# A change to a kernel

A Trainium2 kernel in Tile for eight cores. Each change is traced through the code before it is run; then its result is given, and at the end why.

## The inputs

From the reference program:

~~~python
D_MODEL = 1024
BATCH = 1
SEQ = 1024
DEPTH = 1
N_Q_HEADS = 8
N_KV_HEADS = 2
HEAD_DIM = 64
Q_GROUP = N_Q_HEADS // N_KV_HEADS
ATTN_WIDTH = N_Q_HEADS * HEAD_DIM
KV_WIDTH = N_KV_HEADS * HEAD_DIM
WINDOW = 128
BLOCK = 128
N_BUCKETS = 32
MAX_DISTANCE = 128
NEG_INF = -1e30
SSM_WIDTH = D_MODEL // 2
SSM_GROUP = 16
SSM_GROUPS = SSM_WIDTH // SSM_GROUP
SSM_STATE = 64
DT_MIN = 1e-3
DT_MAX = 1e-1
N_BRANCHES = 2
D_FF = 4 * D_MODEL
IN_WIDTH = ATTN_WIDTH + 2 * KV_WIDTH + SSM_WIDTH + N_BRANCHES * D_MODEL
SPLITS = (ATTN_WIDTH, ATTN_WIDTH + KV_WIDTH, ATTN_WIDTH + 2 * KV_WIDTH,
          ATTN_WIDTH + 2 * KV_WIDTH + SSM_WIDTH, ATTN_WIDTH + 2 * KV_WIDTH + SSM_WIDTH + D_MODEL)
RMS_EPS = 1e-6
kernel_name = "hybrid_swa_sink_s5_gated_block"
_drawn_inputs = setup_float32
def setup_float32(seed: int = 0) -> dict:
    key = jax.random.key(0)
    ks = jax.random.split(key, 24)
    f32 = jnp.float32
    nrm = lambda k, shape, scale: jax.random.normal(k, shape, f32) * scale
    n_idx = jnp.arange(SSM_STATE, dtype=f32)
    return {
        "x": jax.random.normal(ks[0], (BATCH, SEQ, D_MODEL), f32),
        "norm_mix_pre": 1.0 + nrm(ks[1], (DEPTH, D_MODEL), 0.05),
        "norm_mix_post": 1.0 + nrm(ks[2], (DEPTH, D_MODEL), 0.05),
        "norm_mlp_pre": 1.0 + nrm(ks[3], (DEPTH, D_MODEL), 0.05),
        "norm_mlp_post": 1.0 + nrm(ks[4], (DEPTH, D_MODEL), 0.05),
        "w_in": nrm(ks[5], (DEPTH, D_MODEL, IN_WIDTH), D_MODEL ** -0.5),
        "rel_bias": nrm(ks[6], (N_BUCKETS, N_Q_HEADS), 0.5),
        "sinks": nrm(ks[7], (DEPTH, N_Q_HEADS), 0.5),
        "lam_re": -0.5 + nrm(ks[8], (DEPTH, SSM_GROUPS, SSM_STATE), 0.02),
        "lam_im": math.pi * n_idx + nrm(ks[9], (DEPTH, SSM_GROUPS, SSM_STATE), 0.02),
        "log_dt": jax.random.uniform(ks[10], (DEPTH, SSM_GROUPS), f32,
                                     math.log(DT_MIN), math.log(DT_MAX)),
        "b_re": nrm(ks[11], (DEPTH, SSM_GROUPS, SSM_STATE, SSM_GROUP), SSM_GROUP ** -0.5),
        "b_im": nrm(ks[12], (DEPTH, SSM_GROUPS, SSM_STATE, SSM_GROUP), SSM_GROUP ** -0.5),
        "c_re": nrm(ks[13], (DEPTH, SSM_GROUPS, SSM_GROUP, SSM_STATE), SSM_STATE ** -0.5),
        "c_im": nrm(ks[14], (DEPTH, SSM_GROUPS, SSM_GROUP, SSM_STATE), SSM_STATE ** -0.5),
        "d_skip": nrm(ks[15], (DEPTH, SSM_WIDTH), 1.0),
        "w_glu": nrm(ks[16], (DEPTH, SSM_WIDTH, SSM_WIDTH), SSM_WIDTH ** -0.5),
        "w_attn_branch": nrm(ks[17], (DEPTH, ATTN_WIDTH, D_MODEL), ATTN_WIDTH ** -0.5),
        "w_ssm_branch": nrm(ks[18], (DEPTH, SSM_WIDTH, D_MODEL), SSM_WIDTH ** -0.5),
        "w_out": nrm(ks[19], (DEPTH, D_MODEL, D_MODEL), D_MODEL ** -0.5),
        "w_ff_in": nrm(ks[20], (DEPTH, D_MODEL, D_FF), D_MODEL ** -0.5),
        "w_ff_out": nrm(ks[21], (DEPTH, D_FF, D_MODEL), D_FF ** -0.5),
    }
def setup_float32(seed=0):
    import zlib
    import numpy as np
    out = dict(_drawn_inputs(seed))
    spreads = {}
    factors = {'sinks': 23.348, 'lam_re': 64.0, 'b_re': 2.729, 'b_im': 2.8, 'c_re': 2.741, 'c_im': 2.772}
    for name, (base, spread) in spreads.items():
        noise = np.random.default_rng([zlib.crc32(name.encode()), seed]).standard_normal(out[name].shape)
        drawn = base * np.exp(spread * noise) if base else spread * noise
        out[name] = __import__('jax').numpy.asarray(drawn.astype(out[name].dtype))
    for name, factor in factors.items():
        out[name] = (out[name] * factor).astype(out[name].dtype)
    return out
def setup_inputs():
    return {k: jnp.asarray(v).astype(jnp.bfloat16) for k, v in setup_float32(0).items()}
~~~

## The kernel

This version passes the check below.

~~~python
import math
import numpy as np
import concourse.bass as bass
from concourse import mybir
from concourse.kernels.custom_comms import mesh
F32 = mybir.dt.float32
BF = mybir.dt.bfloat16
ACT = mybir.ActivationFunctionType
ALU = mybir.AluOpType
AX = mybir.AxisListType
GROUPS = [list(range(8))]
ALL = ("core_a", "core_b", "hbm")
EPS = 1e-6
NA = 34
NJ = NA + 2
NK = NJ + 128
MAGIC = 12582912.0
TAGS = {
    "oall0": "wu", "oall1": "wq", "fb": "wg0",
    "wo0": "cw1_w0", "wo1": "cw1_w1", "wo2": "cv1_w0", "wo3": "cv1_w1",
    "cv2_w0": "cv1_w0", "cv2_w1": "cv1_w1", "cw2_w0": "cw1_w0", "cw2_w1": "cw1_w1",
    "ang": "wf1", "rnd": "wf2", "o2": "bias", "trig": "wf1b",
    "x1b": "wb", "h2": "gs", "ob": "wa", "tg2": "x_halo", "zT": "x_halo", "x1t": "pr",
    "fa0": "ma", "fa1": "x_halo",
}
H2A, FT, FR = ("wu", "wq"), ("wu", "wq"), ("wab", "wsb")
def input_shard_spec():
    return {
        "w_ff_in": (None, None, ALL), "w_ff_out": (None, ALL, None),
    }
def _bf16(a):
    import ml_dtypes
    return np.asarray(a, np.float32).astype(ml_dtypes.bfloat16)
def _consts():
    ident = np.eye(128, dtype=np.float32)
    zg = np.zeros((128, 4, 240), np.float32)
    for g in range(4):
        for c in range(16):
            zg[16 * g + c, g, 112 + c] = 1.0
    zt = np.zeros((128, 8, 112), np.float32)
    for t in range(8):
        for c in range(16):
            zt[16 * t + c, t, 48 + c] = 1.0
    m = np.zeros(NK, np.float32)
    off = np.zeros((128, NK), np.float32)
    m[0:8] = m[8:16] = np.arange(7, -1, -1)
    m[16:25] = m[25:34] = np.arange(9)
    m[NA:NA + 2] = 1
    m[NJ:] = 8 * np.arange(128)
    for half, (a1, a2, q1, q2) in enumerate(((.25, .5, .25, .5), (0., .25, .5, .75))):
        r = slice(64 * half, 64 * half + 64)
        off[r, 0:8] = a1
        off[r, 8:16] = a2
        off[r, 16:25] = q1
        off[r, 25:34] = q2
        off[r, NA] = .25
    mo = np.stack([np.broadcast_to(m, (128, NK)), off], 1)
    d = 255 - np.arange(384)
    dd = np.maximum(d, 1).astype(np.float32)
    big = 16 + (np.log(dd / np.float32(16)) / np.float32(math.log(8)) * np.float32(16)).astype(np.int32)
    big = np.minimum(big, 31)
    bk = np.where(np.maximum(d, 0) < 16, np.maximum(d, 0), big)
    oh = np.zeros((33, 384), np.float32)
    ok = (d >= 0) & (d < 128)
    oh[bk[ok], np.nonzero(ok)[0]] = 1.0
    oh[32, ~ok] = -1e30
    selc = np.zeros((8, 128, 48), np.float32)
    for s in range(8):
        for g in range(4):
            for a in range(3):
                selc[s, 32 * a + 8 * g + s, 4 * a + g] = 1.0
        for k in range(16):
            selc[s, 96 + k, 12 + k] = 1.0
            selc[s, 16 * s + k, 32 + k] = 1.0
        selc[s, :, 28] = -1e30 if s == 0 else 0.0
    zsel = np.zeros((128, 240), np.float32)
    for r in range(8):
        for t in range(16):
            zsel[16 * r + t, 112 + t] = 1.0
    return ident, zg, zt, mo, oh, selc, zsel
def kernel(tc, ins, outs):
    nc = tc.nc
    ident_n, zg_n, zt_n, mo_n, oh_n, selc_n, zsel_n = _consts()
    ident_d = nc.inline_tensor(_bf16(ident_n), "c_ident")
    flip_d = nc.inline_tensor(_bf16(ident_n[::-1].copy()), "c_flip")
    zg_d = nc.inline_tensor(_bf16(zg_n.reshape(128, -1)), "c_zg")
    zt_d = nc.inline_tensor(_bf16(zt_n.reshape(128, -1)), "c_zt")
    mo_d = nc.inline_tensor(_bf16(mo_n.reshape(128, -1)), "c_mo")
    oh_d = nc.inline_tensor(_bf16(oh_n), "c_oh")
    selc_d = nc.inline_tensor(_bf16(selc_n), "c_selc")
    zsel_d = nc.inline_tensor(_bf16(zsel_n), "c_zsel")
    vec_d = nc.dram_tensor("bias_vec", [8, 384], BF)
    pid = nc.partition_id()
    SYNC = mybir.DependencyInfo(mybir.DependencyClass.Sync, mybir.DependencyReason.DATA)
    import contextlib
    with contextlib.ExitStack() as st:
        cp = st.enter_context(tc.sbuf_pool(name="cp", bufs=1))
        early = contextlib.ExitStack()
        ps_m = early.enter_context(tc.psum_pool(name="ps_m", bufs=8))
        def bank(name, dt=F32, pool=None):
            return (pool or ps_m).tile([128, 512 if dt == F32 else 1024], dt, name=name, tag="ps")
        def T(shape, dt, name):
            return cp.tile(shape, dt, name=name, tag=TAGS.get(name, name))
        def half(tags, name):
            r = []
            for i, tg in enumerate(tags):
                t = cp.tile([128, 2, 2, 8, 128], BF, name=f"{name}{i}", tag=TAGS.get(tg, tg))
                r += [t[:, 0], t[:, 1]]
            return r
        V, G, S, P = nc.vector, nc.gpsimd, nc.scalar, nc.tensor
        ET = mybir.EngineType
        st.enter_context(tc.manual_schedule(engines={ET.PE, ET.DVE, ET.Activation, ET.SP, ET.Pool}))
        x2 = ins["x"][0]
        x_own = T([128, 1024], BF, "x_own")
        x_halo = T([128, 1024], BF, "x_halo")
        ident = T([128, 128], BF, "ident")
        selc = T([128, 48], BF, "selc")
        pt_in = T([96, 128], BF, "pt_in")
        g_in = T([16, 128], BF, "g_in")
        ldt = T([128, 4], BF, "ldt")
        def mine(n, pat, **kw):
            return ins[n][0].rearrange(pat, s=8, **kw)[bass.ds(pid, 1)].squeeze(0)
        nc.sync.dma_start(out=x_own[:], in_=x2[bass.ds(pid * 128, 128), :])
        nc.scalar.dma_start(out=ident[:], in_=ident_d[:, :])
        nc.scalar.dma_start(out=pt_in[0:32, :].rearrange("g (a p) -> g a p", a=2),
                            in_=ins["lam_re"][0].unsqueeze(1).to_broadcast([32, 2, 64]))
        nc.scalar.dma_start(out=pt_in[32:64, :].rearrange("g (a p) -> g a p", a=2),
                            in_=ins["lam_im"][0].unsqueeze(1).to_broadcast([32, 2, 64]))
        for i, n in enumerate(("norm_mix_pre", "norm_mlp_pre")):
            nc.gpsimd.dma_start(out=g_in[8 * i:8 * i + 8, :], in_=ins[n][0].rearrange("(k p) -> k p", p=128))
        nc.gpsimd.dma_start(out=pt_in[64:96, :].rearrange("g (s c) -> g s c", s=8),
                            in_=ins["d_skip"][0].rearrange("(g c) -> g c", c=16).unsqueeze(1).to_broadcast([32, 8, 16]))
        S.preload_act_table_set("natural_log_exp_and_others")
        nc.sync.dma_start(out=selc[:], in_=selc_d[bass.ds(pid, 1)].squeeze(0))
        nc.sync.dma_start(out=ldt[:], in_=mine("log_dt", "(g s) -> s g").partition_broadcast(128))
        wu = T([128, 8, 512], BF, "wu")
        wkv = T([128, 8, 256], BF, "wkv")
        wq = T([128, 8, 512], BF, "wq")
        wg = [T([128, 8, 512], BF, f"wg{i}") for i in range(2)]
        wgB = T([128, 2, 8, 512], BF, "wgB")
        wg += [wgB[:, 0], wgB[:, 1]]
        wglu = T([128, 4, 512], BF, "wglu")
        wab = T([128, 4, 1024], BF, "wab")
        wsb = T([128, 4, 1024], BF, "wsb")
        win = ins["w_in"][0]
        chain = []
        def wload(out, in_):
            i = nc.sync.dma_start(out=out, in_=in_)
            if len(chain) >= 4:
                tc.add_manual_dep(i.ins, chain[-4].name, SYNC, reason="order of loads")
            chain.append(i.ins)
        def wcols(out, src, c0, n, parts):
            for a in range(parts):
                k = 8 // parts
                wload(out[:, a * k:(a + 1) * k, :],
                      src[a * k * 128:(a + 1) * k * 128, c0:c0 + n].rearrange("(k p) c -> p k c", p=128))
        mo = T([128, 2, NK], BF, "mo")
        bt = [T([128, 4, 16], BF, f"bt{i}") for i in range(2)]
        call = T([128, 2, 4, 64], BF, "call")
        relb = T([33, 8], BF, "relb")
        oh = T([33, 384], BF, "oh")
        def wcol(out, src, c0, n, a, parts):
            k = 8 // parts
            wload(out[:, a * k:(a + 1) * k, :],
                  src[a * k * 128:(a + 1) * k * 128, c0:c0 + n].rearrange("(k p) c -> p k c", p=128))
        def load_b(t, n, h):
            nc.sync.dma_start(out=t[64 * h:64 * h + 64], in_=mine(n, "(g s) p c -> s p g c"))
        def load_c(i, n):
            nc.sync.dma_start(out=call[:, i], in_=ins[n][0].rearrange("g c p -> (g c) p").rearrange("(j q) p -> q j p", q=128))
        sk = T([128, 8], BF, "sk")
        flip = T([128, 128], BF, "flip")
        wcol(wu, win, 768, 512, 0, 4)
        wcol(wu, win, 768, 512, 1, 4)
        nc.sync.dma_start(out=mo[:].rearrange("p a j -> p (a j)"), in_=mo_d[:, :])
        wcol(wu, win, 768, 512, 2, 4)
        load_b(bt[0], "b_re", 0)
        wcol(wu, win, 768, 512, 3, 4)
        load_b(bt[0], "b_re", 1)
        wload(x_halo[:], x2[bass.ds(((pid + 7) % 8) * 128, 128), :])
        load_b(bt[1], "b_im", 0)
        load_c(0, "c_re")
        load_b(bt[1], "b_im", 1)
        wcol(wkv, win, 512, 256, 0, 2)
        load_c(1, "c_im")
        nc.sync.dma_start(out=relb[0:32, :], in_=ins["rel_bias"][:, :])
        wcol(wkv, win, 512, 256, 1, 2)
        nc.sync.dma_start(out=oh[:], in_=oh_d[:, :])
        wcol(wq, win, 0, 512, 0, 4)
        nc.sync.dma_start(out=sk[:], in_=ins["sinks"][0].partition_broadcast(128))
        wcol(wq, win, 0, 512, 1, 4)
        nc.sync.dma_start(out=flip[:], in_=flip_d[:, :])
        wcol(wq, win, 0, 512, 2, 4)
        def tt(eng, out, a, b, op):
            return eng.tensor_tensor(out, a, b, op)
        fl = lambda a: a.rearrange("p g k -> p (g k)")
        epst = T([128, 1], F32, "epst")
        mhalf = T([128, 1], F32, "mhalf")
        lnhalf = T([128, 1], F32, "lnhalf")
        ones = T([128, 128], F32, "ones")
        wz = T([128, 512], BF, "wz")
        V.memset(wz[:], 0.0)
        def warm(n):
            wmp = bank("wmp")
            for _ in range(n):
                P.matmul(wmp[:], wz[:, 0:128], wz[:], start=True, stop=True)
        warm(9)
        zg = T([64, 4, 240], BF, "zg")
        zt = T([128, 8, 112], BF, "zt")
        G.memset(zg[:], 0.0)
        G.memset(zt[:], 0.0)
        G.tensor_copy(zg[:, :, 112:128], ident[0:64, 0:64].rearrange("p (g c) -> p g c", g=4))
        G.tensor_copy(zt[:, :, 48:64], ident[:].rearrange("p (t c) -> p t c", t=8))
        V.memset(epst[:], EPS)
        V.memset(ones[:], 1.0)
        V.memset(lnhalf[:], math.log(0.5))
        V.memset(relb[32:33, :], 1.0)
        V.memset(mhalf[:], -0.5)
        Bpad = T([128, 4, 15, 16], BF, "Bpad")
        Epad = T([128, 4, 16, 16], BF, "Epad")
        Rt = T([128, 4, 128], F32, "Rt")
        gc = T([128, 4, 128], BF, "gc")
        gg = T([128, 4, 128], BF, "gg")
        for ap in (Bpad[:], Epad[:, :, 0:7, :], Rt[:, :, 0:1], gc[:, :, 0:1], gg[:, :, 0:1]):
            V.memset(ap, 0.0)
        junk = T([128, 1024], BF, "junk")
        dt = T([128, 4], F32, "dt")
        ss = T([128, 1], F32, "rs_ss")
        rs = T([128, 1], F32, "rs")
        gtp = bank("gtp")
        P.matmul(gtp[:, 0:16], g_in[:], ident[0:16, 0:16], start=True, stop=True)
        gpre = T([128, 16], F32, "gpre")
        V.tensor_copy(gpre[:], gtp[:, 0:16])
        gmix, gmlp = gpre[:, 0:8], gpre[:, 8:16]
        S.activation(junk[:], x_own[:], ACT.Square, accum_out=ss[:])
        S.activation(dt[:], ldt[:], ACT.Exp)
        S.activation(rs[:], ss[:], ACT.Ln, bias=epst[:], scale=1.0 / 1024)
        S.activation(rs[:], rs[:], ACT.Exp, scale=-0.5)
        hT = T([128, 8, 128], BF, "hT")
        tp = bank("hT_tp", BF)
        for k in range(8):
            P.transpose(tp[:, 128 * k:128 * k + 128], x_own[:, 128 * k:128 * k + 128], ident[:])
        for q in range(2):
            tt(V, hT[:, 4 * q:4 * q + 4, :], tp[:, 512 * q:512 * q + 512].rearrange("p (k t) -> p k t", k=4),
               gmix[:, 4 * q:4 * q + 4].unsqueeze(2).to_broadcast([128, 4, 128]), ALU.mult)
        ptp = bank("ptp")
        P.matmul(ptp[:, 0:12], pt_in[:], selc[0:96, 0:12], start=True, stop=True)
        pt = T([128, 12], F32, "pt")
        V.tensor_copy(pt[:], ptp[:, 0:12])
        lr, li, dcol = pt[:, 0:4], pt[:, 4:8], pt[:, 8:12]
        warm(5)
        lrdt = T([128, 4], F32, "lrdt")
        phi = T([128, 4], F32, "phi")
        tw = T([128, 4], F32, "tw")
        drs = T([128, 128], F32, "drs")
        V.tensor_scalar(drs[:], ident[:], rs[:], None, ALU.mult)
        tt(V, phi[:], li, dt[:], ALU.mult)
        tt(V, lrdt[:], lr, dt[:], ALU.mult)
        V.tensor_scalar(phi[:], phi[:], 1.0 / (2 * math.pi), None, ALU.mult)
        marg = T([128, 4, NA], F32, "marg")
        tt(V, marg[:], mo[:, 0, 0:NA].unsqueeze(1).to_broadcast([128, 4, NA]),
           lrdt[:].unsqueeze(2).to_broadcast([128, 4, NA]), ALU.mult)
        V.tensor_scalar(tw[:], phi[:], MAGIC, MAGIC, ALU.add, ALU.subtract)
        rbp = bank("rbp")
        P.matmul(rbp[:, 0:128], ones[:], drs[:], start=True, stop=True)
        rsb = T([128, 128], F32, "rsb")
        V.tensor_copy(rsb[:], rbp[:, 0:128])
        mag = T([128, 4, NA], F32, "mag")
        S.activation(mag[:], marg[:], ACT.Exp)
        S.preload_act_table(ACT.Sin)
        tt(V, phi[:], phi[:], tw[:], ALU.subtract)
        trig = T([128, 4, NJ], F32, "trig")
        CS = T([128, 2, 4, 128], F32, "CS")
        ang = T([128, 4, NK], F32, "ang")
        rnd = T([128, 4, NK], F32, "rnd")
        Ct, St = CS[:, 0], CS[:, 1]
        TWO_PI = 2 * math.pi * (1 - 1e-6)
        for g in range(4):
            V.scalar_tensor_tensor(ang[:, g, 0:NJ], mo[:, 0, 0:NJ], phi[:, g:g + 1], mo[:, 1, 0:NJ], ALU.mult, ALU.add)
        V.tensor_scalar(rnd[:, :, 0:NJ], ang[:, :, 0:NJ], MAGIC, MAGIC, ALU.add, ALU.subtract)
        tt(V, ang[:, :, 0:NJ], ang[:, :, 0:NJ], rnd[:, :, 0:NJ], ALU.subtract)
        S.activation(trig[:], ang[:, :, 0:NJ], ACT.Sin, scale=TWO_PI)
        up = [bank(f"up{g}") for g in range(4)]
        for k in range(8):
            for g in range(4):
                P.matmul(up[g][:, 0:128], wu[:, k, 128 * g:128 * g + 128], hT[:, k, :], start=(k == 0), stop=(k == 7))
        sm = T([128, 12, 4], F32, "sm")
        ar, ai, den, t0, t1, fr, fi, nr = [sm[:, i, :] for i in range(8)]
        tt(V, t0, lr, lr, ALU.mult)
        tt(V, t1, li, li, ALU.mult)
        tt(V, den, t0, t1, ALU.add)
        V.reciprocal(den, den)
        a8, r8 = ang[:, :, NJ:NK], rnd[:, :, NJ:NK]
        for g in range(4):
            G.tensor_scalar(a8[:, g], mo[:, 0, NJ:NK], phi[:, g:g + 1], None, ALU.mult)
        u_own = T([128, 4, 8, 16], BF, "u_own")
        for g in range(4):
            tt(V, u_own[:, g], up[g][:, 0:128].rearrange("p (k s) -> p s k", s=8),
               rsb[:].rearrange("p (k s) -> p s k", s=8), ALU.mult)
        uT = T([64, 8, 128], BF, "uT")
        mesh.tile_mesh_alltoall_device(tc, uT[:], u_own[:].rearrange("p g s k -> p g (s k)"), "R (S c) g t -> S (g c) R t",
                                       sizes=dict(c=16), replica_groups=GROUPS)
        G.tensor_scalar(r8, a8, MAGIC, MAGIC, ALU.add, ALU.subtract)
        tt(G, a8, a8, r8, ALU.subtract)
        warm(4)
        ctp = bank("ctp")
        for i in range(2):
            for j in range(4):
                for h in range(2):
                    P.matmul(ctp[64 * h:64 * h + 64, 64 * i + 16 * j:64 * i + 16 * j + 16], call[:, i, j, :], selc[:, 32:48], start=True, stop=True)
        cT = T([128, 2, 4, 16], F32, "cT")
        S.copy(cT[:].rearrange("p a g c -> p (a g c)"), ctp[:, 0:128])
        pw = T([128, 4, NA], F32, "pw")
        tt(V, pw[:], trig[:, :, 0:NA], mag[:], ALU.mult)
        vp_ = bank("biasvec")
        P.matmul(vp_[0:8, 0:384], relb[:], oh[:], start=True, stop=True)
        bvec = T([8, 384], BF, "bvec")
        S.copy(bvec[:], vp_[0:8, 0:384])
        bias = T([128, 8, 256], BF, "bias")
        wcol(wq, win, 0, 512, 3, 4)
        wcol(wg[0], win, 1280, 512, 0, 4)
        wcol(wg[0], win, 1280, 512, 1, 4)
        nc.sync.dma_start(out=vec_d[:, :], in_=bvec[:])
        wcol(wg[0], win, 1280, 512, 2, 4)
        wcol(wg[0], win, 1280, 512, 3, 4)
        for a in range(2):
            wload(wab[64 * a:64 * a + 64], ins["w_attn_branch"][0][256 * a:256 * a + 256].rearrange("(j d) c -> d j c", d=64))
        nc.sync.dma_start(out=bias[:], in_=bass.AP(vec_d, 0, [[1, 128], [384, 8], [1, 256]]))
        wload(wglu[:], ins["w_glu"][0].rearrange("(k p) o -> p k o", p=128))
        wcols(wg[1], win, 1280 + 512, 512, 4)
        for a in range(4):
            wload(wsb[:, a, :], ins["w_ssm_branch"][0][128 * a:128 * a + 128])
        wcols(wg[2], win, 1280 + 1024, 512, 4)
        wcols(wg[3], win, 1280 + 1536, 512, 4)
        m1 = mag[:, :, 6]
        tt(V, ar, m1, trig[:, :, NA], ALU.mult)
        tt(V, ai, m1, trig[:, :, NA + 1], ALU.mult)
        V.tensor_scalar(nr, ar, -1.0, None, ALU.add)
        tt(V, fi, ai, lr, ALU.mult)
        tt(V, t1, ai, li, ALU.mult)
        tt(V, t0, nr, lr, ALU.mult)
        tt(V, ar, nr, li, ALU.mult)
        tt(V, fr, t0, t1, ALU.add)
        tt(V, fi, fi, ar, ALU.subtract)
        tt(V, fr, fr, den, ALU.mult)
        tt(V, fi, fi, den, ALU.mult)
        A1, A2, Q1, Q2 = pw[:, :, 0:8], pw[:, :, 8:16], pw[:, :, 16:25], pw[:, :, 25:34]
        F1 = T([128, 4, 8], F32, "F1")
        F2 = T([128, 4, 8], F32, "F2")
        ft = T([128, 2, 4, 8], F32, "ft")
        b8 = lambda a: a.unsqueeze(2).to_broadcast([128, 4, 8])
        tt(V, F1[:], A1, b8(fr), ALU.mult)
        tt(V, ft[:, 0], A2, b8(fi), ALU.mult)
        tt(V, F2[:], A2, b8(fr), ALU.mult)
        tt(V, ft[:, 1], A1, b8(fi), ALU.mult)
        tt(V, F1[:], F1[:], ft[:, 0], ALU.add)
        tt(V, F2[:], F2[:], ft[:, 1], ALU.subtract)
        def cmul(eng, out, X1, Y1, X2, Y2, op, n, name):
            bx = lambda a: a.unsqueeze(3).to_broadcast([128, 4, n, 16])
            by = lambda a: a.unsqueeze(2).to_broadcast([128, 4, n, 16])
            w0 = T([128, 4, n, 16], F32, name + "_w0")
            w1 = T([128, 4, n, 16], F32, name + "_w1")
            tt(eng, w0[:], bx(X1), by(Y1), ALU.mult)
            tt(eng, w1[:], bx(X2), by(Y2), ALU.mult)
            tt(eng, out, w0[:], w1[:], op)
        BR, BI = bt[0][:], bt[1][:]
        V1 = T([128, 4, 8, 16], BF, "V1")
        V2 = T([128, 4, 8, 16], BF, "V2")
        W2 = T([128, 4, 8, 16], BF, "W2")
        cmul(G, Epad[:, :, 7:16, :], Q1, cT[:, 0], Q2, cT[:, 1], ALU.add, 9, "cw1")
        G.tensor_copy(Rt[:, :, 1:128], mag[:, :, 24:25].to_broadcast([128, 4, 127]))
        cmul(G, W2[:], Q2[:, :, 1:9], cT[:, 0], Q1[:, :, 1:9], cT[:, 1], ALU.subtract, 8, "cw2")
        cmul(V, V1[:], F1[:], BR, F2[:], BI, ALU.add, 8, "cv1")
        V.tensor_copy(Bpad[:, :, 7, :], V1[:, :, 7, :])
        rs8 = T([128, 1], F32, "rs8")
        V.tensor_scalar(rs8[:], rs[:], 0.125, None, ALU.mult)
        hTh = T([128, 8, 128], BF, "hTh")
        tph = bank("hTh_tp", BF)
        for k in range(8):
            P.transpose(tph[:, 128 * k:128 * k + 128], x_halo[:, 128 * k:128 * k + 128], ident[:])
        warm(4)
        kv = [T([128, 256], BF, f"kv{i}") for i in range(2)]
        def keys(i, h, r):
            kp = bank(f"kp{i}")
            for k in range(8):
                P.matmul(kp[:, 0:256], h[:, k, :], wkv[:, k, :], start=(k == 0), stop=(k == 7))
            S.activation(kv[i][:], kp[:, 0:256], ACT.Copy, scale=r[:])
        S.activation(Ct, a8, ACT.Sin, scale=TWO_PI / 2)
        S.activation(Ct, Ct, ACT.Square)
        S.activation(St, a8, ACT.Sin, scale=TWO_PI)
        Up = bank("Up")
        for g in range(4):
            if g == 2:
                warm(2)
            for s in range(8):
                P.matmul(Up[:, 128 * g:128 * g + 128], zg[0:64, g, 112 - 16 * s:240 - 16 * s], uT[:, :, 16 * s:16 * s + 16],
                         start=(s == 0), stop=(s == 7))
        U = T([128, 4, 128], BF, "U")
        S.copy(fl(U[:]), Up[:])
        vp = bank("vp", BF)
        Vt = []
        def vtrans(i, v):
            for g in range(4):
                P.transpose(vp[:, 512 * i + 128 * g:512 * i + 128 * g + 128], v[:, g].rearrange("p s c -> p (s c)"), ident[:])
            vt = T([128, 4, 128], BF, f"Vt{i}")
            S.copy(fl(vt[:]), vp[:, 512 * i:512 * i + 512])
            Vt.append(vt)
        def vmul(i):
            vv = bank(f"v{i}p")
            for g in range(4):
                P.matmul(vv[:, 128 * g:128 * g + 128], Vt[i][:, g, :], U[:, g, :], start=True, stop=True)
            return vv
        vtrans(0, V1)
        cmul(V, V2[:], F1[:], BI, F2[:], BR, ALU.subtract, 8, "cv2")
        V.tensor_scalar(Ct, Ct, -2.0, 1.0, ALU.mult, ALU.add)
        keys(1, hT, rs)
        vtrans(1, V2)
        dg = T([128, 4, 128], BF, "dg")
        for g in range(4):
            V.tensor_scalar(dg[:, g, :], ident[:], dcol[:, g:g + 1], None, ALU.mult)
        hTs = T([128, 8, 128], BF, "hTs")
        V.scalar_tensor_tensor(hTs[:], hT[:], 0.5, rsb[:].unsqueeze(1).to_broadcast([128, 8, 128]), ALU.mult, ALU.mult)
        v1p = vmul(0)
        v2p = vmul(1)
        S.preload_act_table(ACT.Gelu_apprx_tanh)
        tz = bank("tz")
        Mt = T([128, 4, 128], BF, "Mt")
        for g in range(4):
            o = tz[:, 128 * g:128 * g + 128]
            P.matmul(o, dg[:, g, :], ident[:], start=True, stop=False)
            for s in range(8):
                P.matmul(o, Bpad[:, g, 7 - s:15 - s, :].rearrange("p s c -> p (s c)"),
                         Epad[:, g, 7 - s:15 - s, :].rearrange("p s c -> p (s c)"), start=False, stop=(s == 7))
        rsh_ss = T([128, 1], F32, "rsh_ss")
        rsh_v = T([128, 1], F32, "rsh_v")
        rsh = T([128, 1], F32, "rsh")
        for k in range(8):
            S.activation(hTh[:, k, :], tph[:, 128 * k:128 * k + 128], ACT.Copy, scale=gmix[:, k:k + 1])
        S.copy(fl(Mt[:]), tz[:])
        S.activation(junk[:], x_halo[:], ACT.Square, accum_out=rsh_ss[:])
        r3 = lambda a: a.rearrange("p (g k) -> p g k", g=4)
        wa = T([128, 4, 128], F32, "wa")
        wb = T([128, 4, 128], F32, "wb")
        tt(V, wa[:], r3(v1p[:]), Ct, ALU.mult)
        tt(V, wb[:], r3(v2p[:]), St, ALU.mult)
        tt(V, wa[:], wa[:], wb[:], ALU.add)
        gs = T([128, 4, 128], F32, "gs")
        V.tensor_tensor_scan(fl(gs[:]), fl(Rt[:]), fl(wa[:]), 0.0, ALU.mult, ALU.add)
        tt(V, gc[:, :, 1:128], gs[:, :, 0:127], Ct[:, :, 0:127], ALU.mult)
        tt(V, gg[:, :, 1:128], gs[:, :, 0:127], St[:, :, 0:127], ALU.mult)
        V.tensor_scalar(rsh_v[:], rsh_ss[:], 1.0 / 1024, EPS, ALU.mult, ALU.add)
        G.tensor_tensor(rsh[:], rsh_v[:], mhalf[:], ALU.pow)
        V.tensor_scalar(bias[:, :, 0:128], bias[:, :, 0:128], selc[:, 28:29], None, ALU.add)
        qp = bank("qp")
        for k in range(8):
            P.matmul(qp[:], hT[:, k, :], wq[:, k, :], start=(k == 0), stop=(k == 7))
        warm(1)
        yp = bank("yp")
        z = T([128, 4, 128], BF, "z")
        keys_h = lambda: keys(0, hTh, rsh)
        for g in range(4):
            o = yp[:, 128 * g:128 * g + 128]
            P.matmul(o, Mt[:, g, :], U[:, g, :], start=True, stop=False)
            P.matmul(o, Epad[:, g, 8:16, :].rearrange("p s c -> p (s c)"), gc[:, g, :], start=False, stop=False)
            P.matmul(o, W2[:, g].rearrange("p s c -> p (s c)"), gg[:, g, :], start=False, stop=True)
        S.activation(fl(z[:]), yp[:], ACT.Gelu_apprx_tanh)
        q_sb = T([128, 4, 2, 64], BF, "q_sb")
        S.activation(q_sb[:], qp[:].rearrange("p (a j d) -> p j a d", a=2, j=4), ACT.Copy, scale=rs8[:])
        keys_h()
        zp = [bank("zp0"), bank("zp1")]
        zT = T([64, 1024], BF, "zT")
        zTv = zT[:].rearrange("p (k t) -> p t k", t=8)
        for q in range(2):
            for t in range(4 * q, 4 * q + 4):
                for g in range(4):
                    P.matmul(zp[q][0:64, 128 * (t % 4):128 * (t % 4) + 128], zt[:, t, 48 - 16 * g:112 - 16 * g], z[:, g, :],
                             start=(g == 0), stop=(g == 3))
        V.tensor_copy(zTv[:, 0:4, :], zp[0][0:64, :].rearrange("p (t k) -> p t k", t=4))
        V.tensor_copy(zTv[:, 4:8, :], zp[1][0:64, :].rearrange("p (t k) -> p t k", t=4))
        zr = T([128, 4, 128], BF, "zr")
        mesh.tile_mesh_alltoall_device(tc, zr[:], zT[:], "R (g c) (S t) -> S (R c) g t", sizes=dict(g=4, c=16, t=128),
                                       replica_groups=GROUPS)
        qkp = bank("qkp", BF)
        for i in range(2):
            P.transpose(qkp[:, 512 + 128 * i:640 + 128 * i], kv[i][:, 0:128], ident[:])
        for j in range(4):
            P.transpose(qkp[:, 128 * j:128 * j + 128], q_sb[:, j].rearrange("p a d -> p (a d)"), ident[:])
        qkT = T([128, 6, 128], BF, "qkT")
        S.copy(qkT[:].rearrange("p j t -> p (j t)"), qkp[:, 0:768])
        S.preload_act_table(ACT.Exp)
        sinks = T([128, 8], F32, "sinks")
        V.tensor_copy(sinks[:], sk[:])
        mx = T([128, 8], F32, "mx")
        nm = T([128, 8], F32, "nm")
        sums = T([128, 8], F32, "sums")
        gt = T([128, 4, 512], BF, "gt")
        def gate(i):
            gp = bank(f"gp{i}")
            for m in range(4):
                for k in range(8):
                    P.matmul(gp[:, 128 * m:128 * m + 128], wg[i][:, k, 128 * m:128 * m + 128], hTs[:, k, :], start=(k == 0), stop=(k == 7))
            return gp
        def gate_t(i, gp):
            S.activation(gt[:, i, :], gp[:], ACT.Tanh)
        pr = T([128, 4, 2, 256], BF, "pr")
        for n in range(4):
            b = bank(f"sp{n}")
            a = n // 2
            for i in range(2):
                j = 2 * (n % 2) + i
                o = b[:, 256 * i:256 * i + 256]
                P.matmul(o, flip[:], bias[:, 2 * n + i, :], start=True, stop=False)
                P.matmul(o, qkT[64 * a:64 * a + 64, j, :], qkT[64 * a:64 * a + 64, 4:6, :].rearrange("p i t -> p (i t)"),
                         start=False, stop=True)
            V.tensor_reduce(mx[:, 2 * n:2 * n + 2], b[:].rearrange("p (a k) -> p a k", a=2), AX.X, ALU.max)
            c = slice(2 * n, 2 * n + 2)
            tt(V, mx[:, c], mx[:, c], sinks[:, c], ALU.max)
            V.tensor_scalar(nm[:, c], mx[:, c], -1.0, None, ALU.mult)
            for h in (2 * n, 2 * n + 1):
                S.activation(pr[:, h % 4, h // 4, :], b[:, 256 * (h % 2):256 * (h % 2) + 256], ACT.Exp, bias=nm[:, h:h + 1], accum_out=sums[:, h:h + 1])
        es = T([128, 8], F32, "es")
        tt(V, es[:], sinks[:], nm[:], ALU.add)
        S.activation(es[:], es[:], ACT.Exp)
        gp0 = gate(0)
        tt(V, sums[:], sums[:], es[:], ALU.add)
        V.reciprocal(sums[:], sums[:])
        for a in range(2):
            for j in range(4):
                h = j + 4 * a
                V.tensor_scalar(pr[:, j, a, :], pr[:, j, a, :], sums[:, h:h + 1], None, ALU.mult)
        gate_t(0, gp0)
        glp = bank("glp")
        for m in range(4):
            for k in range(4):
                P.matmul(glp[:, 128 * m:128 * m + 128], wglu[:, k, 128 * m:128 * m + 128], zr[:, k, :], start=(k == 0), stop=(k == 3))
        tg = T([128, 4, 128], BF, "tg")
        S.activation(fl(tg[:]), glp[:], ACT.Tanh, scale=0.5)
        prT = T([128, 2, 2, 4, 128], BF, "prT")
        for i in range(2):
            pp = bank(f"pp{i}", BF)
            for a in range(2):
                for j in range(4):
                    n = a * 4 + j
                    P.transpose(pp[:, 128 * n:128 * n + 128], pr[:, j, a, 128 * i:128 * i + 128], ident[:])
            (S.copy if i else V.tensor_copy)(prT[:, i].rearrange("p a j t -> p (a j t)"), pp[:])
        gp1 = gate(1)
        op = bank("op")
        for a in range(2):
            for i in range(2):
                P.matmul(op[64 * a:64 * a + 64, :], kv[i][:, 128 + 64 * a:192 + 64 * a], prT[:, i, a].rearrange("p j t -> p (j t)"),
                         start=(i == 0), stop=(i == 1))
        z2 = T([128, 4, 128], BF, "z2")
        V.scalar_tensor_tensor(fl(z2[:]), fl(tg[:]), 1.0, fl(zr[:]), ALU.add, ALU.mult)
        aT = T([128, 4, 128], BF, "aT")
        V.tensor_copy(fl(aT[:]), op[:])
        gate_t(1, gp1)
        ma = T([128, 2, 512], BF, "ma")
        mg = T([128, 2, 512], BF, "mg")
        tg2 = T([128, 2, 512], BF, "tg2")
        ysp = []
        for n in range(2):
            yb = bank(f"ys{n}")
            for m in range(4):
                c = 512 * n + 128 * m
                for g in range(4):
                    P.matmul(yb[:, 128 * m:128 * m + 128], wsb[:, g, c:c + 128], z2[:, g, :], start=(g == 0), stop=(g == 3))
            ysp.append(yb)
        for n in range(2):
            yb = bank(f"ya{n}")
            for m in range(4):
                c = 512 * n + 128 * m
                for j in range(4):
                    P.matmul(yb[:, 128 * m:128 * m + 128], wab[:, j, c:c + 128], aT[:, j, :], start=(j == 0), stop=(j == 3))
            V.scalar_tensor_tensor(ma[:, n, :], gt[:, n, :], 1.0, yb[:], ALU.add, ALU.mult)
        for n in range(2):
            gate_t(2 + n, gate(2 + n))
            V.tensor_scalar(tg2[:, n, :], gt[:, 2 + n, :], 0.5, 0.5, ALU.mult, ALU.add)
            tt(V, mg[:, n, :], tg2[:, n, :], ysp[n][:], ALU.mult)
            tt(V, mg[:, n, :], mg[:, n, :], ma[:, n, :], ALU.add)
        S.preload_act_table_set("natural_log_exp_and_others")
        gpost = T([128, 1024], BF, "gpost")
        gq = T([128, 256], BF, "gq")
        zsel = T([128, 240], BF, "zsel")
        wo = [T([128, 2, 1024], BF, f"wo{i}") for i in range(4)]
        wf1 = T([128, 8, 512], BF, "wf1")
        wf2 = T([128, 4, 1024], BF, "wf2")
        for a in range(4):
            wload(wo[a][:], ins["w_out"][0][256 * a:256 * a + 256].rearrange("(k p) c -> p k c", p=128))
        wload(gpost[:], ins["norm_mix_post"][0].partition_broadcast(128))
        wload(zsel[:], zsel_d[:, :])
        wcols(wf1, ins["w_ff_in"][0], 0, 512, 4)
        for a in range(4):
            wload(wf2[:, a, :], ins["w_ff_out"][0][128 * a:128 * a + 128])
        for q in range(4):
            nc.sync.dma_start(out=gq[32 * q:32 * q + 32, :], in_=ins["norm_mlp_post"][0][256 * q:256 * q + 256].partition_broadcast(32))
        mT = mg[:].rearrange("p n (m t) -> p (n m) t", t=128)
        s2 = T([128, 2], F32, "s2")
        wop = [bank("wop0"), bank("wop1")]
        def wout(n, k):
            P.matmul(wop[n][:], mT[:, k, :], wo[k // 2][:, k % 2, 512 * n:512 * n + 512], start=(k == 0), stop=(k == 7))
        for n in range(2):
            for k in range(4):
                wout(n, k)
        for n in range(2):
            for k in range(4, 8):
                wout(n, k)
            S.activation(junk[:, 0:512], wop[n][:], ACT.Square, accum_out=s2[:, n:n + 1])
        s2s = T([128, 1], F32, "s2s")
        tt(V, s2s[:], s2[:, 0:1], s2[:, 1:2], ALU.add)
        roh = T([128, 1], F32, "roh")
        S.activation(roh[:], s2s[:], ACT.Ln, bias=epst[:], scale=0.25 / 1024)
        S.activation(roh[:], roh[:], ACT.Exp, bias=lnhalf[:], scale=-0.5)
        warm(8)
        x1 = T([128, 1024], BF, "x1b")
        x1t = T([128, 1024], BF, "x1t")
        ss3 = T([128, 2], F32, "ss3")
        x1p = bank("x1p", BF)
        h2 = T([128, 8, 128], BF, "h2")
        for n in range(2):
            c = slice(512 * n, 512 * n + 512)
            V.scalar_tensor_tensor(x1t[:, c], wop[n][:], roh[:], gpost[:, c], ALU.mult, ALU.mult)
            tt(V, x1[:, c], x1t[:, c], x_own[:, c], ALU.add)
            for k in range(4 * n, 4 * n + 4):
                P.transpose(x1p[:, 128 * k:128 * k + 128], x1[:, 128 * k:128 * k + 128], ident[:])
        for q in range(4):
            o, i_ = h2[:, 2 * q:2 * q + 2, :].rearrange("p k t -> p (k t)"), x1p[:, 256 * q:256 * q + 256]
            if q < 3:
                S.copy(o, i_)
            else:
                V.tensor_copy(o, i_)
        x1q = T([128, 4, 256], BF, "x1q")
        for h in range(2):
            xqp = bank(f"xqp{h}")
            for pi in (2 * h, 2 * h + 1):
                for q in range(4):
                    P.matmul(xqp[32 * q:32 * q + 32, 256 * (pi % 2):256 * (pi % 2) + 256], ident[:, 32 * pi:32 * pi + 32],
                             x1[:, 256 * q:256 * q + 256], start=True, stop=True)
            S.copy(x1q[:, 2 * h:2 * h + 2, :].rearrange("p a c -> p (a c)"), xqp[:])
        gs1 = T([128, 32], F32, "gs1")
        gsum = T([128, 128], F32, "gsum")
        vals = T([128, 4, 2], F32, "vals")
        V.memset(vals[:], 0.0)
        V.tensor_reduce(gs1[:], ident[:].rearrange("p (q t) -> p t q", q=4), AX.X, ALU.add)
        V.tensor_copy(gsum[:].rearrange("p (q t) -> p q t", q=4), gs1[:].unsqueeze(1).to_broadcast([128, 4, 32]))
        for k in range(8):
            V.tensor_scalar(wf1[:, k, :], wf1[:, k, :], gmlp[:, k:k + 1], None, ALU.mult)
        for n in range(2):
            c = slice(512 * n, 512 * n + 512)
            S.activation(junk[:, c], x1[:, c], ACT.Square, accum_out=ss3[:, n:n + 1])
        ss3s = T([128, 1], F32, "ss3s")
        tt(V, ss3s[:], ss3[:, 0:1], ss3[:, 1:2], ALU.add)
        lnsq = T([128, 1], F32, "lnsq")
        sq = T([128, 1], F32, "sq")
        S.activation(lnsq[:], ss3s[:], ACT.Ln, bias=epst[:], scale=1.0 / 1024)
        S.activation(sq[:], lnsq[:], ACT.Exp, scale=-1.0)
        for pi in range(4):
            r = slice(32 * pi, 32 * pi + 32)
            V.tensor_scalar(vals[r, pi, 0:1], lnsq[r], -1.0, None, ALU.mult)
            V.tensor_scalar(vals[r, pi, 1:2], sq[r], sq[r], 1.0 / 1024, ALU.mult, ALU.mult)
        h2a = half(H2A, "h2a")
        warm(8)
        with tc.collective(replica_groups=GROUPS, shared_outs=h2a, sems=4) as cc:
            for i in range(4):
                inc = cc.remote_dma_broadcast_einops(h2a[i], h2[:, 2 * i:2 * i + 2, :], remote_sem=cc.sems[i], repeat="R p a t -> S p a R t")
                cc.wait_inc(cc.sems[i], inc, acquire=[h2a[i]])
        early.close()
        fb = T([128, 4, 8, 8, 16], BF, "fb")
        with tc.psum_pool(name="ps_f", bufs=8, reuse_waits="tile") as pf:
            fps = [[bank(f"f{m}{n}", F32, pf) for n in range(2)] for m in range(4)]
            def ff1(k, m, n):
                P.matmul(fps[m][n][:], wf1[:, k, 128 * m:128 * m + 128],
                         h2a[k // 2][:, k % 2, 4 * n:4 * n + 4, :].rearrange("p r t -> p (r t)"), start=(k == 0), stop=(k == 7))
            for k in range(6):
                for m in range(4):
                    for n in range(2):
                        ff1(k, m, n)
            for m in range(4):
                for n in range(2):
                    ff1(6, m, n)
                    ff1(7, m, n)
                    fa = T([128, 512], BF, f"fa{n}")
                    S.activation(fa[:], fps[m][n][:], ACT.Relu)
                    fv = fa[:].rearrange("p (s b t) -> p s b t", s=4, b=8)
                    tt(V, fb[:, m, :, 4 * n:4 * n + 4, :].rearrange("p b s t -> p s b t"), fv, fv, ALU.mult)
        ps_o = st.enter_context(tc.psum_pool(name="ps_o", bufs=4, reuse_waits="tile"))
        ps_e = st.enter_context(tc.psum_pool(name="ps_e", bufs=4, reuse_waits="tile"))
        fT = half(FT, "fT")
        fr_ = half(FR, "fr")
        v2 = lambda a: a.rearrange("p a r t -> p (a r t)")
        fT = [v2(a)[:, 1024 * i:1024 * i + 1024] for a in fT for i in range(2)]
        fr_ = [v2(a)[:, 1024 * i:1024 * i + 1024] for a in fr_ for i in range(2)]
        ov = outs[0][0].rearrange("(r x t) (q c) -> x q t r c", r=8, x=4, q=4)
        outp = cp.tile([128, 4, 8, 256], BF, name="outp", tag="wgB")
        s4 = T([128, 4], F32, "s4")
        r4 = T([128, 4], F32, "r4")
        o2 = T([128, 4, 256], F32, "o2")
        ob = T([128, 4, 256], BF, "ob")
        fin = {}
        def ffn2(b, mid=None):
            for n in range(2):
                o = bank(f"o{b}{n}", F32, ps_o)
                for m in range(4):
                    P.matmul(o[:], fb[:, m, b].rearrange("p s t -> p (s t)"), wf2[:, m, 512 * n:512 * n + 512], start=(m == 0), stop=(m == 3))
                c = slice(512 * n, 512 * n + 512)
                if n == 0:
                    V.tensor_copy(fT[b][:, c], o[:])
                    if mid:
                        mid()
                else:
                    S.copy(fT[b][:, c], o[:])
            inc = cc.remote_dma_broadcast_einops(fr_[b], fT[b], remote_sem=cc.sems[b], rearrange="R (S p) f -> S (R p) f", sizes=dict(p=16))
            cc.wait_inc(cc.sems[b], inc, acquire=[fr_[b]])
        def fold(pi):
            f = bank(f"fin{pi}", F32, ps_e)
            for q in range(4):
                for i in range(2):
                    P.matmul(f[32 * q:32 * q + 32, 0:256], zsel[:, 112 - 16 * i:144 - 16 * i],
                             fr_[2 * pi + i][:, 256 * q:256 * q + 256], start=(i == 0), stop=(i == 1))
            S.activation(junk[:, 0:256], f[:, 0:256], ACT.Square, accum_out=s4[:, pi:pi + 1])
            fin[pi] = f
        def total(pi):
            t = bank(f"tot{pi}", F32, ps_e)
            P.matmul(t[:, 0:1], gsum[:], s4[:, pi:pi + 1], start=True, stop=True)
            c = r4[:, pi:pi + 1]
            S.activation(c, t[:, 0:1], ACT.Ln, bias=epst[:], scale=vq[:, pi, 1:2])
            S.activation(c, c, ACT.Exp, bias=vq[:, pi, 0:1], scale=-0.5)
            V.scalar_tensor_tensor(o2[:, pi, :], fin[pi][:, 0:256], c, gq[:], ALU.mult, ALU.mult)
            tt(V, ob[:, pi, :], o2[:, pi, :], x1q[:, pi, :], ALU.add)
        def gather(pi):
            inc = cc.remote_dma_broadcast_einops(outp[:, pi], ob[:, pi, :], remote_sem=cc.sems[8 + pi], repeat="R p f -> S p R f")
            cc.wait_inc(cc.sems[8 + pi], inc, acquire=[outp[:, pi]])
            for q in range(4):
                nc.sync.dma_start(out=ov[pi, q], in_=outp[32 * q:32 * q + 32, pi])
        vlp = bank("vlp", F32, ps_e)
        P.matmul(vlp[:, 0:8], gsum[:], vals[:].rearrange("p a b -> p (a b)"), start=True, stop=True)
        vq = T([128, 4, 2], F32, "vq")
        V.tensor_copy(vq[:].rearrange("p a b -> p (a b)"), vlp[:, 0:8])
        with tc.collective(replica_groups=GROUPS, shared_outs=[*fr_, outp[:]], sems=12) as cc:
            for b in range(4):
                ffn2(b)
            fold(0)
            ffn2(4, lambda: total(0))
            gather(0)
            ffn2(5)
            fold(1)
            ffn2(6, lambda: total(1))
            gather(1)
            ffn2(7)
            fold(2)
            total(2)
            gather(2)
            fold(3)
            total(3)
            gather(3)
~~~

## The check

Each version is built for the chip and then run in the instruction-level simulator with its race detector on. The run must end, and the outputs must be finite and agree with the reference within bounds. A version can fail by a data race, a semaphore race, a deadlock, NaN or inf, wrong values, a read of memory that it has not written, or a refusal by the build. The simulator fills memory that was never written with NaN and refuses most reads of bytes that still belong to an earlier tile. Tile gives a tile its slot at its first write; tiles of one tag take their slots in the order in which the code first writes them, while other ready work may be reordered; a deadlock over slots is found when the kernel is built. The race detector takes semaphore waits and drains, with what follows from them, as order. Queue order serves between TensorE's matmuls and transposes, except in the row-tile case below; on another engine it does not order a compute instruction's write after an earlier compute instruction's read, whatever the distance. It also counts as data races, when nothing orders them, two engines on one PSUM bank and 32-partition quadrant, reads included; two matmuls from different row tiles of one tiling mode into one bank and quadrant; and two Pool instructions in which different Q7 cores both read or both write the same 16 partitions, the cores being counted from each operand's start partition. A wait on an engine's compute instruction covers its earlier compute instructions. Most reads of SBUF or PSUM bytes last written under another tensor's name are refused, padding included.

## Change 1, to the kernel above

~~~diff
--- before.py
+++ after.py
@@ -3,6 +3,7 @@
 import concourse.bass as bass
 from concourse import mybir
 from concourse.kernels.custom_comms import mesh
+from concourse import libnrt
 F32 = mybir.dt.float32
 BF = mybir.dt.bfloat16
 ACT = mybir.ActivationFunctionType
@@ -695,6 +696,8 @@
         o2 = T([128, 4, 256], F32, "o2")
         ob = T([128, 4, 256], BF, "ob")
         fin = {}
+        arms = [libnrt.ArmIdentity(k, n=libnrt.TRN2_NUM_CORES_PER_NODE) for k in range(libnrt.TRN2_NUM_CORES_PER_NODE)]
+        place = {a.logical: a.pa for a in arms}
         def ffn2(b, mid=None):
             for n in range(2):
                 o = bank(f"o{b}{n}", F32, ps_o)
@@ -726,10 +729,17 @@
             V.scalar_tensor_tensor(o2[:, pi, :], fin[pi][:, 0:256], c, gq[:], ALU.mult, ALU.mult)
             tt(V, ob[:, pi, :], o2[:, pi, :], x1q[:, pi, :], ALU.add)
         def gather(pi):
-            inc = cc.remote_dma_broadcast_einops(outp[:, pi], ob[:, pi, :], remote_sem=cc.sems[8 + pi], repeat="R p f -> S p R f")
-            cc.wait_inc(cc.sems[8 + pi], inc, acquire=[outp[:, pi]])
-            for q in range(4):
-                nc.sync.dma_start(out=ov[pi, q], in_=outp[32 * q:32 * q + 32, pi])
+            sem = cc.sems[8 + pi]
+            for arm in tc.SwitchCoreId([ET.Pool, ET.SP], n=libnrt.TRN2_NUM_CORES_PER_NODE):
+                rank = arm.logical % 8
+                home = place[arm.logical - rank]
+                cc.remote_dma(outp[:, pi, rank, :], ob[:, pi, :], remote_sem=sem, pid=home.pnc, routing_id=home.rid,
+                              dma_engine_mask=libnrt.get_dma_mask_from_physical(arm.pa.phys, home.phys))
+                if rank == 0:
+                    cc.wait_inc(sem, sum(bin(libnrt.get_dma_mask_from_physical(place[arm.logical + r].phys, home.phys)).count("1")
+                                         for r in range(8)), acquire=[outp[:, pi]])
+                    for q in range(4):
+                        nc.sync.dma_start(out=ov[pi, q], in_=outp[32 * q:32 * q + 32, pi])
         vlp = bank("vlp", F32, ps_e)
         P.matmul(vlp[:, 0:8], gsum[:], vals[:].rearrange("p a b -> p (a b)"), start=True, stop=True)
         vq = T([128, 4, 2], F32, "vq")
~~~

### Trace

1. Hunks in order.
 - An import of `libnrt`.
 - Before `ffn2`, host-side `arms` (one `ArmIdentity` per core of a node) and `place`, a map from logical id to physical address. No device memory.
 - The body of `gather(pi)`. The eight-way broadcast into `outp[:, pi]` becomes one `cc.remote_dma` per core, into `outp[:, pi, rank, :]` on the group's first core, inside `tc.SwitchCoreId([ET.Pool, ET.SP], ...)`. The wait on `cc.sems[8 + pi]` and the four stores run only where `rank == 0`. Touched: `outp` (tag `wgB`), `ob`, semaphores 8 to 11 and the output.

2. Names. `place` is keyed by `a.logical`. A node has 16 chips of 8 NeuronCores, so 128 arms if the constant is the node's core count. Logical id 0: rank 0, `home = place[0]`. Logical id 5: rank 5, `home = place[0]`. Logical id 13: rank 5, `home = place[8]`. Logical id 127: rank 7, `home = place[120]`. No key is missing if logical ids run 0 to 127. `ET` is bound earlier in `kernel`. `cc` is a free name of `gather`, bound by the last `with` before the first call, as in `ffn2`.

3. Shapes. `outp` is [128, 4, 8, 256] bf16, so `outp[:, pi, rank, :]` is [128, 256], and `ob[:, pi, :]` is [128, 256]. Both have the partition in dim 0 and 512 contiguous bytes per partition, with no cast. Pool issuing a plain DMA is legal; no PSUM operand appears.

4. Do the bytes land where the broadcast put them? The old pattern `R p f -> S p R f` put source R at `outp[p, pi, R, :]`. The new destination index is `rank = arm.logical % 8`, which is R for the group `list(range(8))`. Rank 0 writes r = 0 of its own buffer, rank 3 r = 3, rank 7 r = 7: all eight slices. The stores read `outp[32 * q:32 * q + 32, pi]`, [32, 8, 256], into `ov[pi, q]`, whose axes are t, r, c = 32, 8, 256. They agree, and every element read on the home core has a writer.

5. Semaphore count. The Trainium skill's DMA page says each participating engine's last descriptor posts a strongly ordered +1, and only the full count means all data landed. The wait sums the set bits of the mask from each source `place[arm.logical + r]` to `home.phys`, r = 0..7; each sender passes `get_dma_mask_from_physical(arm.pa.phys, home.phys)`, the same function on the same pair. With masks of m0..m7 bits, increments total m0+...+m7 and the wait needs exactly that, including the home's self-send. How `cc.remote_dma` turns a mask into increments is not printed; the two sides are consistent if it is one per masked engine.

6. Can another increment meet that wait? `ffn2` uses `cc.sems[b]`, b = 0..7. `gather` uses 8, 9, 10 and 11, once each; `sems=12` covers them. Partial counts from several senders share one semaphore, but the wait asks for the complete sum, so no early arrival of one sender stands in for another's missing engine. On the seven other cores semaphores 8 to 11 receive nothing and nothing waits on them.

7. Could a home core wait for ever? Home reaches `gather(0)` after its own `ffn2(4)` broadcast. A peer sends slice 0 after `total(0)`, which needs `fold(0)`, hence `fr_[0]` and `fr_[1]`, broadcast by home in the first two `ffn2` calls. Even if home's Pool blocks in the switch, those sends are earlier. Middle trip: `gather(1)` at a peer needs `fold(1)`, reading `fr_[2]`, `fr_[3]`, sent in the first loop. Last: `gather(3)` needs `fr_[6]`, `fr_[7]`; home's `ffn2(7)` precedes `gather(2)`. Every peer's send depends only on home broadcasts issued before the matching wait, so no cycle forms.

8. Is the buffer free at the receiver? `outp` takes the slot of `wgB`, last read by the `gate(2)` and `gate(3)` matmuls. It stays in `shared_outs=[*fr_, outp[:]]`. The dependency also runs through data: `gather(0)` at any sender needs home's `fr_` broadcasts, whose operand needs home's FFN, and that needs the mixing output, which consumes gates 2 and 3. So home's old reads of the slot finish before any peer can send. The home's self-send follows the same chain locally.

9. Source and store order. `ob[:, pi, :]` is written by VectorE in `total(pi)`, before `gather(pi)`, and each `pi` has its own columns; no later write hits them. The four SP stores read `outp[..., pi]` after `wait_inc(..., acquire=[outp[:, pi]])`, in the same arm. SP is in the switch's engine list, as is Pool. Later gathers write other `pi` columns, so no write-after-read arises.

10. Output on the other cores. Formerly each of the eight cores wrote the whole [1024, 1024] result through `ov`. Now only rank 0 stores; ranks 1 to 7 leave their `outs` untouched. Is that a fault? The four calls on rank 0 write x = 0..3, all q, t, r and c: a complete output there. Whether the comparison reads a copy on every core or one complete result is not settled by any printed line. `input_shard_spec` covers inputs only. If all copies were read, unwritten bytes would come out as NaN.

11. Space. No new tile; `outp` keeps its 16 KiB per partition. The switch adds code: four switches of 128 arms, each with one remote DMA and, in sixteen arms, a wait and four stores. The Trainium skill gives no total instruction limit.

12. Weighing. Shapes, slices, semaphore totals, slot order and the absence of a cycle all close. The riskiest new access is the remote write into home's `outp[:, pi, rank, :]`; it is closed by the wait on the sum of the same masks with `acquire=[outp[:, pi]]`. The remaining doubts are the seven unwritten output copies and the mask-to-increment rule, neither decided by printed lines. The forecast is a pass with moderate confidence; if it fails, unwritten output appearing as NaN is the likeliest form.

Verdict before the run: it passes the check (chance of passing: 60 in 100).

### Result

The version passed the check.

## Why change 1 passed

A near version read memory that it had not written, or went out of bounds:

~~~text
concourse.bass_interp.WorkerFailure: Worker process crashed during simulation: 2 (exit code 1), 3 (exit code 1), 4 (exit code 1), 5 (exit code 1), 6 (exit code 1), 7 (exit code 1), 8 (exit code 1)
Worker 2 raised RuntimeError: Attempt to read data for sbuf tensor outp_1276 (id: 154) accessed memory that's potentially conflicting with
- wgB_131 (line 104, id: 18)
(The other workers' errors are in this exception's `raised`, and on stderr.)
~~~

From that version to this one:

~~~diff
--- before.py
+++ after.py
@@ -731,5 +731,5 @@
         def gather(pi):
             sem = cc.sems[8 + pi]
-            for arm in tc.SwitchCoreId([ET.Pool], n=libnrt.TRN2_NUM_CORES_PER_NODE):
+            for arm in tc.SwitchCoreId([ET.Pool, ET.SP], n=libnrt.TRN2_NUM_CORES_PER_NODE):
                 rank = arm.logical % 8
                 home = place[arm.logical - rank]
@@ -739,6 +739,6 @@
                     cc.wait_inc(sem, sum(bin(libnrt.get_dma_mask_from_physical(place[arm.logical + r].phys, home.phys)).count("1")
                                          for r in range(8)), acquire=[outp[:, pi]])
-            for q in range(4):
-                nc.sync.dma_start(out=ov[pi, q], in_=outp[32 * q:32 * q + 32, pi])
+                    for q in range(4):
+                        nc.sync.dma_start(out=ov[pi, q], in_=outp[32 * q:32 * q + 32, pi])
         vlp = bank("vlp", F32, ps_e)
         P.matmul(vlp[:, 0:8], gsum[:], vals[:].rearrange("p a b -> p (a b)"), start=True, stop=True)
~~~

The easiest place to break was the four stores. Only the group's first core receives data: every `cc.remote_dma` targets `home`. On the other seven cores `outp`, which takes the slot of tag `wgB`, is not written, so its bytes still belong to `wgB`.

The near version put the stores after the switch, so all eight cores ran them. Its message lists workers 2 to 8 and, for worker 2, names `outp_1276` against `wgB_131`; worker 1, the one not listed, is likely the home core. The rule, from the check's text and the message, is that most reads of SBUF or PSUM bytes last written under another tensor's name are refused, a store's read of `outp` among them.

Here the stores sit under `if rank == 0:`, so the other cores do not read `outp`. SP joined the engine list because the stores are SP instructions now inside an arm.

On the home core `cc.wait_inc` only declares a count; the stores wait for it through `acquire=[outp[:, pi]]`, inside the same arm. That count is the sum of the bits of the masks with which the eight ranks send. Each sender fills its own `outp[:, pi, rank, :]`, so all eight slices are written before the stores. Each `pi` has its own semaphore, 8 to 11. Behaviour on a chip: not run.

The trace in hindsight. Step 9 decided it, with step 10: the stores stand in the home arm and wait through `acquire=`. The trace did not consider that a read of `outp` on ranks 1 to 7 would be refused.

Step 6 is false in "receive nothing and nothing waits on them": no peer sends to those semaphores, but the join pads the other arms up to the largest count, and every announced count is waited for at the kernel's end. Step 7 is false in "depends only on home broadcasts": each `fr_[b]` gathers blocks from all eight ranks. The order still holds, since every rank issues those broadcasts before the matching gather.

Step 5's mask-to-increment rule and step 10's unwritten outputs rested on unprinted behaviour. The pass settles both for the simulator: the counts met, and seven cores without stores were accepted.

To carry over. When a broadcast becomes a send to one core and the other cores do not write the destination buffer themselves, check that every later read of it moves under that core's arm, and that the arm's engine list includes the reader's engine.
